# A change to a kernel

A Trainium2 kernel in Tile. Each change is traced through the code before it is run; then its result is given, and at the end why.

## The inputs

From the reference program:

~~~python
D_MODEL = 2048
BATCH = 1
SEQ = 128
DEPTH = 1
DEC_BATCH = 1
DEC_SEQ = 512
PAST_LEN = 128
EPS = 1e-6
GRID_W = 64
NA_HEAD_DIM = 64
NA_W = D_MODEL // 2
NA_HEADS = NA_W // NA_HEAD_DIM
NA_KH = 8
NA_KW = 16
ATTN_BLOCK = 128
SSM_HEADDIM = 64
SSM_W = D_MODEL // 2
SSM_HEADS = SSM_W // SSM_HEADDIM
SSM_GROUPS = 4
SSM_STATE = 128
SSM_CONV = 3
SSM_CHUNK = 128
CONV_CH = SSM_W + 2 * SSM_GROUPS * SSM_STATE
SGU_W = D_MODEL // 2
SGU_GROUPS = 8
SGU_CHUNK = 128
N_IN = 4 * NA_W + CONV_CH + SSM_W + 2 * SSM_HEADS + 3 * SGU_W + 3 * D_MODEL
kernel_name = 'hybrid_na_ssd_sgu_diffusion_step'
_first_inputs = setup_inputs
_narrow_inputs = setup_inputs
~~~

The reference program's inputs, by name, type and shape:

~~~text
x_prompt: float32 [1, 128, 2048]
x_sample: float32 [1, 512, 2048]
c: float32 [1, 2048]
cache_k: float32 [1, 1, 128, 16, 64]
cache_v: float32 [1, 1, 128, 16, 64]
state_ssm_fwd: float32 [1, 1, 16, 64, 128]
state_ssm_bwd: float32 [1, 1, 16, 64, 128]
c_ctx: float32 [2048]
w_mod: float32 [1, 2048, 6144]
b_mod: float32 [1, 6144]
g_pre: float32 [1, 2048]
g_post: float32 [1, 2048]
w_in: float32 [1, 2048, 16416]
rpb: float32 [1, 16, 15, 31]
conv_w: float32 [1, 2048, 3]
conv_b: float32 [1, 2048]
dt_bias: float32 [1, 2, 16]
a_log: float32 [1, 2, 16]
d_skip: float32 [1, 16]
g_ssm: float32 [1, 1024]
w_s: float32 [1, 8, 128, 128]
b_s: float32 [1, 8, 128]
g_sgu: float32 [1, 1024]
w_br_a: float32 [1, 1024, 2048]
w_br_b: float32 [1, 1024, 2048]
w_br_c: float32 [1, 1024, 2048]
w_out: float32 [1, 2048, 2048]
~~~

## The kernel

This version passes the check below. Parts that the changes do not touch are left out, as marked.

~~~python
from contextlib import ExitStack
import concourse.bass as bass
import concourse.tile as tile
from concourse import mybir
from concourse._compat import with_exitstack
F32 = mybir.dt.float32
F32R = mybir.dt.float32r
AF = mybir.ActivationFunctionType
ALU = mybir.AluOpType
PSUM = bass.MemoryType.PSUM
DRAM = bass.MemoryType.DRAM
P = 128
D = 2048
KD = 16
T = 640
NCH = 5
EPS = 1e-6
NEG = -1.0e30
HALF = 320
# ... lines 20 to 22 left out
PC_BMOD, PC_GPRE, PC_CB, PC_CW, PC_GSSM, PC_GSGU, PC_DSK, PC_DTB, PC_ALOG, PC_GPOST = 0, 48, 64, 80, 128, 136, 144, 152, 184, 216
PC_N = 232
NT_Q, NT_K, NT_V, NT_GA, NT_X, NT_B, NT_C, NT_Z, NT_U, NT_GC, NT_GM = 0, 8, 16, 24, 32, 40, 44, 48, 56, 64, 72
WS = (0, 8, 24, 32)
@with_exitstack
def hybrid_step(ctx: ExitStack, tc: tile.TileContext, a: dict, o: dict):
    nc = tc.nc
    V, S, G, TE = nc.vector, nc.scalar, nc.gpsimd, nc.tensor
    const = ctx.enter_context(tc.tile_pool(name="const", bufs=1))
    hp = ctx.enter_context(tc.tile_pool(name="h", bufs=1))
    wring = ctx.enter_context(tc.tile_pool(name="wring", bufs=3))
    dram = ctx.enter_context(tc.tile_pool(name="dram", bufs=1, space=DRAM))
    psum = {}
# ... lines 36 to 41 left out
    sl_dram = {b: dram.tile([P, 8, T], F32, name=f"sl_{b}") for b in "ab"}
    acum_d = dram.tile([2, 16, T], F32, name="acum_d")
    rstd_d = dram.tile([NCH, P], F32, name="rstd_d")
    gate_d = dram.tile([2, KD, P], F32, name="gate_d")
    cm = const.tile([P, 2, P], F32, name="cm")
    ident, ones = cm[:, 0, :], cm[:, 1, :]
    pc = const.tile([P, PC_N], F32, name="pc")
    mhalf = const.tile([P, NCH], F32, name="mhalf")
    V.memset(mhalf, -0.5)
    ssq = const.tile([P, T], F32, name="ssq")
    V.memset(ssq, 0.0)
    gp = ctx.enter_context(tc.tile_pool(name="gp", bufs=1))
    keep_s = ExitStack()
    keep = keep_s.enter_context(tc.tile_pool(name="keep", bufs=1))
    masks = keep.tile([P, 4, P], F32, name="masks")
    tri_f, tri_b, str_f, str_b = (masks[:, i, :] for i in range(4))
    sel = keep.tile([P, 2], F32, name="sel")
    dt = keep.tile([P, 2, NCH, 16], F32, name="dt")
# ... lines 60 to 67 stand in the diff
        return hp.tile([P, T], dtype, tag=f"s{i}", name=nm)
    xT_n = [slot(k, F32, f"xn{k}") for k in range(KD)]
    h_hi = [slot(17 + k, F32R, f"hh{k}") for k in range(KD)]
    h_lo = [None] * KD
    MS = list(range(6, 14)) + list(range(25, 33))
    OS = list(range(17, 25)) + [16, 33] + list(range(6))
    def acc_tile():
        return psum["acc"].tile([P, 2, 512], F32, tag="acc", name="acc")
    turn = [0]
    def sm_tile(i=None):
        if i is None:
            i, turn[0] = turn[0], (turn[0] + 1) % 4
        return psum["sm"].tile([P, 512], F32, tag=f"sm{i}", name=f"sm{i}")
    def rsqrt(out, ss, scale):
        n = out.shape[1]
        V.tensor_scalar(out, ss, scale, EPS, op0=ALU.mult, op1=ALU.add)
        G.tensor_tensor(out, out, mhalf[:, :n], op=ALU.pow)
    def raw_tile():
        return wring.tile([P, 1024], F32, tag="wraw", name="wraw", bufs=5)
    def load_w(src, pool=None, tag="w", bufs=4, first=None, eng=V):
# ... lines 88 to 92 left out
        for k0 in range(0, nk, per):
# ... lines 94 to 99 left out
            rv = raw[:, k0 * ncol:k0 * ncol + n]
# ... lines 101 to 130 left out
    def fetch(upto):
        while len(fetched) < min(upto, len(wseq)):
# ... lines 133 to 147 left out
            s2 = spool["s"].tile([P, n * P], F32, tag="s", name="s2")
# ... lines 149 to 156 left out
            p2 = parts(a12, n)
            G.tensor_tensor(s2, a12, s2, op=ALU.subtract)
            p3 = parts(s2, n)
            fetched.append({1: p1, 2: p2, 3: p3, 4: p4, 5: p5, 6: p6, 7: p7})
# ... lines 161 to 167 left out
    def plain(n, banks):
        ws = take("plain", n)
        for k, (wh, wl) in enumerate(ws):
            for w, x, first, last in ((wh, h_hi, k == 0, False), (wh, h_lo, False, False),
                                      (wl, h_hi, False, k == KD - 1)):
                for s in range(2):
# ... lines 174 to 181 stand in the diff
        done = set()
        for i in seven:
            ps = bank[i][:, :HALF]
            n = len(ws[i])
            for k, ((wh, wl), (bh, bl)) in enumerate(zip(ws[i], B[i])):
# ... lines 187 to 189 left out
            done.add(i)
            if i == 1:
                S.copy(t1, ps)
            if i == 6:
                V.tensor_tensor(u2, bank[6][:, :HALF], t1, op=ALU.add)
            if i in (6, 7) and {6, 7} <= done:
                V.tensor_tensor(u3, bank[7][:, :HALF], u2, op=ALU.add)
            if i in (7, 5) and {6, 7, 5} <= done:
                V.tensor_tensor(c22, bank[5][:, :HALF], u3, op=ALU.add)
            if i in (7, 4) and {6, 7, 4} <= done:
                V.tensor_tensor(c21, u3, bank[4][:, :HALF], op=ALU.subtract)
# ... lines 201 to 210 stand in the diff
        n = src.shape[2]
        nk = 1024 // n
        for k0 in range(0, KD, nk):
            wm = pool.tile([P, nk, n], F32, tag="wm", name="wm", bufs=wbufs)
            nc.sync.dma_start(out=wm, in_=src[:, k0:k0 + nk, :])
            for k in range(k0, k0 + nk):
                q = k % 4
                TE.matmul(ps[32 * q:32 * q + 32, :n], cs[:, k, :], wm[:, k - k0, :],
                          start=(k < 4), stop=(k >= KD - 4), tile_position=(0, 32 * q))
# ... lines 220 to 224 left out
    psx = ExitStack()
    ps0 = psx.enter_context(tc.tile_pool(name="ps0", bufs=1, space=PSUM))
# ... lines 227 to 229 left out
    xp = st.enter_context(tc.tile_pool(name="xp", bufs=3))
    wmp = st.enter_context(tc.tile_pool(name="wm", bufs=2))
# ... lines 232 to 234 left out
    S.activation(cth, csf, AF.Tanh, scale=0.5)
    V.scalar_tensor_tensor(out=csf, in0=cth, scalar=1.0, in1=csf, op0=ALU.add, op1=ALU.mult)
    V.tensor_scalar_mul(csf, csf, 0.5)
    for t in range(NCH):
# ... lines 239 to 249 left out
        rs = xp.tile([P, 1], F32, tag="rs", name="rs")
        V.reduce_sum(rs, ss, axis=mybir.AxisListType.X)
# ... lines 252 to 262 left out
    v_ps = [ps_tile(f"v{t}") for t in range(NCH)]
# ... lines 264 to 274 left out
    for k in range(KD + 2):
# ... lines 276 to 282 left out
        if 1 <= k <= KD:
# ... lines 284 to 293 left out
            for g, sl in enumerate((slice(0, P), slice(P, T))):
                V.tensor_scalar(hf[:, sl], hf[:, sl], mc[:, 1, g:g + 1],
                                mc[:, 0, g:g + 1], op0=ALU.mult, op1=ALU.add)
            nc.sync.dma_start(out=h_dram[:, i, :], in_=hf)
            S.copy(h_hi[i], hf)
            V.tensor_sub(h_lo[i], hf, h_hi[i].bitcast(F32))
        if k >= 2:
# ... lines 301 to 303 left out
            for w, x, first, last in ((uh, h_hi, i == 0, False), (uh, h_lo, False, False), (ul, h_hi, False, i == KD - 1)):
                for s in range(2):
                    TE.matmul(u_ps[s][:, :HALF], w, x[i][:, s * HALF:(s + 1) * HALF], start=first, stop=last)
    st.close()
    with ExitStack() as ph:
        vcp = ph.enter_context(tc.tile_pool(name="vc", bufs=1))
        vc = vcp.tile([P, NCH, 1024], F32, name="vc")
        for t in range(NCH):
            (S.copy if t % 2 else V.tensor_copy)(vc[:, t, 0:512], v_ps[t])
# ... lines 313 to 324 stand in the diff
                        for t in range(NCH):
                            tk = slice(t * P, (t + 1) * P)
                            TE.matmul(v_ps[t][:, :272], h_hi[k][:, tk], wh, start=(k == 0), stop=False)
                            TE.matmul(v_ps[t][:, :272], h_hi[k][:, tk], wl, start=False, stop=False)
                            TE.matmul(v_ps[t][:, :272], h_lo[k][:, tk], wh, start=False, stop=(k == KD - 1))
                nv = 272 if blk == 0 else 240
                for t in range(NCH):
                    (S.copy if t % 2 else V.tensor_copy)(vc[:, t, 512 + 272 * blk:512 + 272 * blk + nv], v_ps[t][:, :nv])
                    if blk == 1:
                        V.tensor_copy(dt_raw[:, t, :], v_ps[t][:, 240:272])
# ... lines 335 to 348 stand in the diff
                st6 = sg.tile([P, 2, 6], F32, tag="st6", name="st6")
                for i in range(2):
                    V.bn_stats(out=st6[:, i, :], in_=vc[:, t, i * 512:(i + 1) * 512])
                mv = sg.tile([P, 2], F32, tag="mv", name="mv")
                V.bn_aggr(out=mv, in_=st6)
                rs = sg.tile([P, 1], F32, tag="rs", name="rs")
                rsqrt(rs, mv[:, 1:2], 1.0)
                V.tensor_scalar(vc[:, t, :], vc[:, t, :], mv[:, 0:1], rs, op0=ALU.subtract, op1=ALU.mult)
            for g in range(8):
                vs1, vs2 = sm_tile(), sm_tile()
                for c in range(NCH):
                    dst = vs1[:, :P] if c == 0 else vs2[:, (c - 1) * P:c * P]
                    TE.matmul(dst, vc[:, c, g * P:(g + 1) * P], ws_t[:, g, :], start=True, stop=True)
                vs = sg.tile([P, T], F32, tag="vs", name="vs")
                gs = pc[:, PC_GSGU + g:PC_GSGU + g + 1]
                V.scalar_tensor_tensor(out=vs[:, :P], in0=vs1[:, :P], scalar=gs, in1=bs_h[:, g, :],
                                       op0=ALU.mult, op1=ALU.add)
# ... lines 366 to 370 left out
        with ExitStack() as st:
            sb = st.enter_context(tc.tile_pool(name="dtp", bufs=1))
            NS = 160
# ... lines 374 to 377 left out
            xr, ab, e, z, z2, sr = (scr[:, NS * i:NS * (i + 1)].rearrange("p (d c h) -> p d c h", d=2, c=NCH)
# ... lines 379 to 414 left out
            for c in range(NCH):
                ps = sm_tile()
                ac = scr[:, 1664 + 32 * c:1696 + 32 * c]
# ... lines 418 to 423 left out
    spool["s"] = cv_s.enter_context(tc.tile_pool(name="sring", bufs=2))
# ... lines 425 to 433 left out
    def post_conv(t, x):
        xq = xpad
        S.copy(xq[:, 1:129], x[0][:, 0:128])
        S.copy(xq[:, 131:323], x[0][:, 128:320])
        S.copy(xq[:, 323:643], x[1])
        y = cvp.tile([P, 642], F32, tag="cvy", name="cvy")
        cw = cwh[:, 16 + 3 * t:16 + 3 * t + 3]
        V.tensor_scalar(y, xq[:, 1:643], cw[:, 1:2], cwh[:, t:t + 1], op0=ALU.mult, op1=ALU.add)
        V.scalar_tensor_tensor(out=y, in0=xq[:, 0:642], scalar=cw[:, 0:1], in1=y, op0=ALU.mult, op1=ALU.add)
        V.scalar_tensor_tensor(out=y, in0=xq[:, 2:644], scalar=cw[:, 2:3], in1=y, op0=ALU.mult, op1=ALU.add)
        r = gp.tile([P, 642], F32, tag="raw", name="cv")
        S.activation(r, y, AF.Tanh)
        V.scalar_tensor_tensor(out=r, in0=r, scalar=1.0, in1=y, op0=ALU.add, op1=ALU.mult)
        nc.sync.dma_start(out=cv_dram[:, t, :P], in_=r[:, :P])
        nc.sync.dma_start(out=cv_dram[:, t, P:], in_=r[:, 130:642])
# ... lines 449 to 452 left out
    def silu_of(x):
        sg = gp.tile([P, T], F32, tag="sg", name="sg")
# ... lines 455 to 464 left out
        G.tensor_tensor(t, t, silu_of(gc), op=ALU.mult)
# ... lines 466 to 468 left out
    def post_gate(b, d, x):
        sg = gp.tile([P, T], F32, tag="sg", name="sg")
# ... lines 471 to 473 left out
    def post_kqv(i, x):
        scale = 0.125 if i >= 16 else 1.0
        t = gp.tile([P, T], F32, tag="sg" if i % 2 else "raw", name="kqv")
# ... lines 477 to 499 left out
    def tmp_g(i):
        return gp.tile([P, HALF], F32, tag=f"u{i}", name=f"u{i}")
    def make_t(k):
        if k % 2:
            sa, sb = slot(15, F32, "ta"), slot(14, F32, "tb")
# ... lines 505 to 507 left out
        else:
            sa = gp.tile([P, T], F32, tag="c2", name="ta")
            nc.sync.dma_start(out=sa, in_=h_dram[:, k, :])
            b21, b22 = [gp.tile([P, HALF], F32, tag=x, name=x) for x in (("u0", "u1"), ("u2", "c1"))[k // 2 % 2]]
# ... lines 512 to 514 left out
        V.tensor_tensor(b12, b12, b11, op=ALU.subtract)
        V.tensor_tensor(b22, b22, b12, op=ALU.subtract)
        V.tensor_tensor(b21, b22, b21, op=ALU.subtract)
# ... lines 518 to 521 left out
    def make_t3(k):
        sa = slot((14, 15)[k // 2 % 2], F32, "tc") if k % 2 else gp.tile([P, T], F32, tag="c2", name="tc")
        b12, b22 = sa[:, H1], sa[:, H2]
        nc.sync.dma_start(out=b12, in_=h_dram[:, k, H2])
        nc.sync.dma_start(out=b22, in_=h_dram[:, k + 8, H2])
# ... lines 527 to 540 stand in the diff
            u = hv
        else:
            post_c(g, u, hv)
        for k in range(i * 8 // len(fill), (i + 1) * 8 // len(fill)):
# ... lines 545 to 555 left out
    def out_g():
        c2 = gp.tile([P, T], F32, tag="c2", name="c2")
        return gp.tile([P, HALF], F32, tag="c1", name="c1"), c2[:, H1], c2[:, H2]
# ... lines 559 to 563 left out
    for n, job in enumerate(rest):
        if n == len(rest) - 1:
            for k, tag in enumerate(("cvy", "bt0", "xpad")):
# ... lines 567 to 573 left out
    for k in range(8):
        if k >= 3:
            tag = ("cvy", "bt0", "xpad")[k % 3]
            oc[k] = cvp.tile([P, 644 if tag == "xpad" else T], F32, tag=tag, name="oc")[:, :T]
# ... lines 578 to 583 stand in the diff
    def operands(br, load):
        out = []
        for k in range(8):
            hl = (slot(OS[2 * k], F32R, f"oh{k}"), slot(OS[2 * k + 1], F32R, f"ol{k}"))
            split_to(hl, load(k))
            out.append(hl)
        branch[br] = out
    def o_tile(br, k):
# ... lines 592 to 599 stand in the diff
        for k, ((wh, wl), (oh, ol)) in enumerate(zip(ws, branch["abc"[b]])):
            for w, x, first, last in ((wh, oh, k == 0, False), (wh, ol, False, False), (wl, oh, False, k == 7)):
                for s in range(2):
                    TE.matmul(ac[:, s, :HALF], w, x[:, s * HALF:(s + 1) * HALF], start=first, stop=last)
        if b == 2:
            merged[d] = slot(MS[d], F32, f"m{d}")
        dst = merged[d] if b == 2 else gt
        V.tensor_tensor(two(dst), two(gt), ac[:, :, :HALF], op=ALU.mult)
        if b < 2:
            G.tensor_tensor(merged[d], merged[d], gt, op=ALU.add)
    todo = []
    def fill_br(n):
# ... lines 612 to 618 stand in the diff
        def conv_tile(t, r):
            nc.sync.dma_start(out=r, in_=cv_dram[:, t, :])
            return r
        def to_tok(src, pool, tag):
            r = pool.tile([P, NCH, P], F32, tag=tag, name="tok_" + tag)
            ac = acc_tile()
            for c in range(NCH):
                dst = ac[:, 0, :P] if c == 0 else ac[:, 1, (c - 1) * P:c * P]
# ... lines 627 to 640 stand in the diff
            c1, c2 = ac[:, 0, :], ac[:, 1, :]
            for c in range(NCH):
                sl = slice(c * P, (c + 1) * P)
                dst = c1[:, :P] if c == 0 else c2[:, (c - 1) * P:c * P]
                TE.matmul(dst, Bt[:, sl], Ct[:, sl], start=True, stop=True)
            for d, m in enumerate((tri_f, tri_b)):
                V.tensor_tensor(cbm[d][:, 0, :], c1[:, :P], m, op=ALU.mult)
                V.tensor_tensor(cbm[d][:, 1:, :], c2.rearrange("p (c q) -> p c q", c=4),
                                m.unsqueeze(1).to_broadcast([P, 4, P]), op=ALU.mult)
            for hpair in range(2):
# ... lines 651 to 657 stand in the diff
                for dst, w in ((xw, wst), (xd, dt)):
                    for d in range(2):
                        G.tensor_tensor(by_head(dst[d]), x_tok.rearrange("p c (e q) -> p c e q", e=2),
                                        w[:, d, :, hs].unsqueeze(3).to_broadcast([P, NCH, 2, 64]), op=ALU.mult)
                As, Ms = [], []
                for e in range(2):
                    h = 2 * t + e
                    A = sb.tile([P, 2, T], F32, tag=f"A{h % 4}", name="A")
                    nc.sync.dma_start(out=A, in_=acum_d[:, h, :].unsqueeze(0).to_broadcast([P, 2, T]))
                    E = [sb.tile([P, T], F32, tag=f"E{h % 4}{d}", name=f"E{d}") if h % 4 < 2 else
                         slot(MS[9 + 2 * (h % 4 - 2) + d], F32, f"E{d}") for d in range(2)]
                    for d in range(2):
# ... lines 670 to 693 stand in the diff
                        TE.matmul(sp[:, i * P:(i + 1) * P], b_tok[:, c, :], xc[:, c, :], start=True, stop=True)
                    TE.matmul(sp[:, 384:512], xc[:, 0, :], b_tok[:, 0, :], start=True, stop=True)
                    for i in range(3):
                        c, cn = order[i], order[i + 1]
                        for e in range(2):
                            es = slice(64 * e, 64 * e + 64)
                            V.scalar_tensor_tensor(out=hd[:, cn - 1, es], in0=hd[:, c - 1, es],
                                                   scalar=cdec[:, d, c, 2 * t + e:2 * t + e + 1],
                                                   in1=sp[:, i * P + 64 * e:i * P + 64 * e + 64],
                                                   op0=ALU.mult, op1=ALU.add)
                    so = s2.tile([P, P], F32, tag="so", name="so")
                    S.copy(so, sp[:, 384:512])
                    nc.scalar.dma_start(out=o["new_state_fwd" if d == 0 else "new_state_bwd"][t * P:(t + 1) * P, :], in_=so)
                    hst.append(hd)
                yp, ys = sm_tile(2), sm_tile(3)
                for c in range(NCH):
                    for d in range(2):
                        for e in range(2):
                            es = slice(64 * e, 64 * e + 64)
                            dst = yp[es, :P] if c == 0 else ys[es, (c - 1) * P:c * P]
                            TE.matmul(dst, chunks(xd[d])[:, c, es], Ms[e][d][:, c * P:(c + 1) * P], start=(d == 0),
                                      stop=(c == 0 and d == 1), tile_position=(0, 64 * e))
                    if c:
                        for d in range(2):
                            for e in range(2):
                                es = slice(64 * e, 64 * e + 64)
# ... lines 720 to 739 stand in the diff
        rcol = const.tile([P, NCH], F32, name="rcol")
        rsqrt(rcol, ps[:, 0:2 * NCH].rearrange("p (c two) -> p c two", two=2)[:, :, 0], 1.0 / 1024)
        ps = sm_tile()
        TE.transpose(ps[:NCH, :P], rcol, ident)
        rrow = gp.tile([NCH, P], F32, tag="c1", name="rrow")
        V.tensor_copy(rrow, ps[:NCH, :P])
        nc.sync.dma_start(out=rstd_d, in_=rrow)
        nc.sync.dma_start(out=ssq, in_=rstd_d.rearrange("c p -> (c p)").unsqueeze(0).to_broadcast([P, T]))
        fill_br(KD)
    def o_norm(k):
        t = o_tile("b", k)
        V.scalar_tensor_tensor(out=t, in0=t, scalar=pc[:, PC_GSSM + k:PC_GSSM + k + 1], in1=ssq,
                               op0=ALU.mult, op1=ALU.mult)
        return t
    operands("b", o_norm)
    todo += [(1, d) for d in range(KD)]
# ... lines 756 to 778 stand in the diff
            sm = at.tile([P, 1], F32, tag="sum", name="sum", bufs=4)
# ... lines 780 to 824 stand in the diff
            TE.transpose(ps[:, :P], kT[:, :P], ident)
            ko = at.tile([P, P], F32, tag="ko", name="ko")
            V.tensor_copy(ko, ps[:, :P])
            nc.sync.dma_start(out=o["new_cache_k"][:, cs_], in_=ko)
            vT = kqv(8 + j, "vT")
            vk = at.tile([P, 8, P], F32, tag="vk", name="vk")
            for half in range(2):
                ps = sm_tile(3)
                for i in range(4):
                    n = 4 * half + i
                    src = vT[:, :P] if n == 0 else loc(vT, 8 * (n - 1), 16)
                    TE.transpose(ps[:, i * P:(i + 1) * P], src, ident)
# ... lines 837 to 842 stand in the diff
            for e in range(2):
                es = slice(64 * e, 64 * e + 64)
                TE.matmul(qk[e][:, :P], qT[es, :P], kT[es, :P], start=True, stop=True)
            for e in range(2):
                mx = at.tile([P, 1], F32, tag="mx", name="mx", bufs=4)
                V.reduce_max(mx, qk[e][:, :P], axis=mybir.AxisListType.X)
                s = at.tile([P, 384], F32, tag="s", name="s", bufs=4)
                V.tensor_copy(s[:, :P], qk[e][:, :P])
                softmax(s[:, :P], P, mx)
                ps = sm_tile(1)
                TE.transpose(ps[:, :P], s[:, :P], ident)
                S.copy(pts[:, e, :P], ps[:, :P])
            op = sm_tile(2)
            for e in range(2):
                es = slice(64 * e, 64 * e + 64)
                TE.matmul(op[es, :P], vk[:, 0, es], pts[:, e, :P], start=True, stop=True, tile_position=(0, 64 * e))
            V.tensor_copy(oT[:, :P], op[:, :P])
            op = sm_tile(2)
            for b in range(4):
                ws = WS[b]
                pts = at.tile([P, 2, 384], F32, tag="pt", name="pt")
                qk = [sm_tile(0), sm_tile(3)]
                for i in range(2):
                    for e in range(2):
                        es = slice(64 * e, 64 * e + 64)
                        qb = loc(qT, 16 * b, 16)[es]
                        if i == 0:
                            TE.matmul(qk[e][:, :256], qb, loc(kT, ws, 32)[es], start=True, stop=True)
                        else:
                            TE.matmul(qk[e][:, 256:384], qb, kc[es, j, :], start=True, stop=True)
# ... lines 873 to 879 stand in the diff
                    for i in range(3):
                        TE.transpose(ps[:, i * P:(i + 1) * P], s[:, i * P:(i + 1) * P], ident)
                    S.copy(pts[:, e, :], ps[:, :384])
                for i in range(3):
                    for e in range(2):
                        es = slice(64 * e, 64 * e + 64)
                        vv = cv[:, j * P + 64 * e:j * P + 64 * e + 64] if i == 2 else vk[:, 1 + ws // 8 + 2 * i, es]
                        TE.matmul(op[es, b * P:(b + 1) * P], vv, pts[:, e, i * P:(i + 1) * P],
# ... lines 888 to 909 stand in the diff
    for k in range(8):
        t = pa.tile([P, T], F32, name=f"oa{k}")
        nc.sync.dma_start(out=t, in_=o_dram["a"][:, k, :])
        branch["a"].append((pa.tile([P, T], F32R, name=f"oah{k}"), pa.tile([P, T], F32R, name=f"oal{k}")))
        split_to(branch["a"][k], t)
    fill_br(KD)
    m_hi, m_lo = [None] * KD, [None] * KD
    for d in range(KD):
        br_tile(0, d)
        if d < 8:
            m_hi[d], m_lo[d] = slot(OS[2 * d], F32R, f"mh{d}"), slot(OS[2 * d + 1], F32R, f"ml{d}")
            split_to((m_hi[d], m_lo[d]), merged[d], G if d in MG else V)
    pas.close()
    p2s.close()
    keep_s.close()
    tp = ctx.enter_context(tc.tile_pool(name="tp2", bufs=1))
    for d in range(8, KD):
        m_hi[d], m_lo[d] = tslot(24 + 2 * (d - 8), F32R, f"mh{d}"), tslot(25 + 2 * (d - 8), F32R, f"ml{d}")
        split_to((m_hi[d], m_lo[d]), merged[d], G if d in MG else V)
    yp = ctx.enter_context(tc.tile_pool(name="y", bufs=1))
    ya = {}
    ssy = [yp.tile([P, 4], F32, name=f"ssy{t}") for t in range(NCH)]
# ... lines 932 to 934 left out
    for t in range(3):
        if t < 2:
            pieces = [tslot(16 + 4 * t + m, F32, f"xr{t}{m}") for m in range(4)]
        else:
            pieces = [gp.tile([P, T], F32, tag=g, name=f"xr{g}") for g in ("raw", "sg", "c2")]
            pieces.append(slot(14, F32, "xr3"))
# ... lines 941 to 953 stand in the diff
            TE.matmul(v_ps[t], m_hi[k][:, tk], wl, start=False, stop=False)
            TE.matmul(v_ps[t], m_lo[k][:, tk], wh, start=False, stop=(k == KD - 1))
        last = []
        for k0, nk in ([(0, 1)] + [(k, 2) for k in range(1, KD - 1, 2)] + [(KD - 1, 1)] if n == 3 else [(k, 2) for k in range(0, KD, 2)]):
            first = None
            if n == 3 and k0 == KD - 5:
                first = [[yp.tile([P, 512], F32R, name=f"{x}{i}_last", tag=f"{x}{i}_last") for x in "hl"] for i in range(2)]
            for jj, (wh, wl) in enumerate(load_w(a["w_out"][n, :, k0:k0 + nk, :], first=first)):
                if k0 + jj >= (KD - 5 if n == 3 else KD - 4):
                    last.append((k0 + jj, wh, wl))
# ... lines 964 to 969 stand in the diff
                for m in range(2):
                    nc.sync.dma_start(out=rt[m], in_=x_rows(t)[:, m * 1024:(m + 1) * 1024])
                xr.append([rt[m // 2][:, (m % 2) * 512:(m % 2) * 512 + 512] for m in range(4)])
        for t in range(NCH):
            for k, wh, wl in last:
                mm(k, t, wh, wl)
# ... lines 976 to 984 stand in the diff
            fin.append(rs)
            for f in {0: (), NCH - 1: (t - 1, t)}.get(t, (t - 1,)):
                dst = o["y_prompt"] if f == 0 else o["y_sample"][(f - 1) * P:f * P]
                for m in range(4):
                    if m == 1 or f < 3 and m == 2:
                        S.activation(ya[f, m], ya[f, m], AF.Copy, scale=fin[f])
                        G.tensor_tensor(xr[f][m], ya[f, m], xr[f][m], op=ALU.add)
                    else:
                        V.scalar_tensor_tensor(out=xr[f][m], in0=ya[f, m], scalar=fin[f], in1=xr[f][m],
                                               op0=ALU.mult, op1=ALU.add)
                    nc.sync.dma_start(out=dst[:, m * 512:(m + 1) * 512], in_=xr[f][m])
def _layout(i):
    import numpy as np
    f = np.float32
    c = {k: np.asarray(v) for k, v in i.items()}
# ... lines 1000 to 1006 left out
    wm = c["w_mod"][0].reshape(16, 128, 3, 2048)
    sc = wm[:, :, :2].reshape(16, 128, 2, 16, 128).transpose(3, 1, 0, 2, 4).reshape(16, 128, 16, 256)
    gt = wm[:, :, 2].reshape(16, 128, 8, 256).transpose(2, 1, 0, 3)
    r["w_ms"], r["w_mg"] = sc, gt
    r["w_br"] = np.stack([c[k][0].reshape(8, 128, 16, 128).transpose(2, 1, 0, 3)
                          for k in ("w_br_a", "w_br_b", "w_br_c")])
    r["w_out"] = c["w_out"][0].reshape(16, 128, 4, 512).transpose(2, 1, 0, 3)
    r["x_prompt"] = c["x_prompt"][0]
    r["x_sample"] = c["x_sample"][0]
    ct = np.zeros((128, 16, 32), f)
    ct[:, :, 0] = c["c_ctx"].reshape(16, 128).T
    ct[:, :, 1] = c["c"][0].reshape(16, 128).T
    r["cT"] = ct
    ch = lambda v, n: v.reshape(n, 128).T
    r["pc"] = np.concatenate([
        ch(c["b_mod"][0], 48), ch(c["g_pre"][0], 16), ch(c["conv_b"][0], 16),
        c["conv_w"][0].reshape(16, 128, 3).transpose(1, 0, 2).reshape(128, 48),
# ... lines 1024 to 1040 stand in the diff
    sel = np.zeros((128, 2), f)
# ... lines 1042 to 1052 stand in the diff
         ("new_state_fwd", (1024, 128), (1, 1, 16, 64, 128)), ("new_state_bwd", (1024, 128), (1, 1, 16, 64, 128))]
def kernel(**inputs):
    import concourse.bacc as _bacc
    from concourse.bass_utils import run_bass_kernel_spmd as _run
# ... lines 1057 to 1061 left out
    for name, shape, _ in _OUTS:
# ... lines 1063 to 1066 left out
    return tuple(r.results[0][f"out_{name}"].reshape(full) for name, _, full in _OUTS)
~~~

## The check

Each version is built for the chip and then run in the instruction-level simulator with its race detector on. The run must end, and the outputs must be finite and agree with the reference within bounds. A version can fail by a data race, a semaphore race, a deadlock, NaN or inf, wrong values, a read of memory that it has not written, or a refusal by the build. The simulator fills memory that was never written with NaN and refuses most reads of bytes that still belong to an earlier tile. Tile gives a tile its slot at its first write; tiles of one tag take their slots in the order in which the code first writes them, while other ready work may be reordered; a deadlock over slots is found when the kernel is built.

## Change 1, to the kernel above

~~~diff
--- before.py
+++ after.py
@@ -60,8 +60,8 @@
     acum = keep.tile([P, 2, NCH, 16], F32, name="acum")
     cdec = keep.tile([P, 2, NCH, 16], F32, name="cdec")
     wst = keep.tile([P, 2, NCH, 16], F32, name="wst")
-    cs = keep.tile([P, KD, 32], F32, name="cs")
-    gcol = keep.tile([P, 2, KD], F32, name="gcol")
+    cs = const.tile([P, KD, 32], F32, name="cs")
+    gcol = const.tile([P, 2, KD], F32, name="gcol")
     cv_s = ExitStack()
     cvp = cv_s.enter_context(tc.tile_pool(name="cvp", bufs=1))
     def slot(i, dtype, nm):
@@ -174,8 +174,8 @@
                     TE.matmul(banks[s][:, :HALF], w, x[k][:, s * HALF:(s + 1) * HALF], start=first, stop=last)
     def pair(job, B, tmp, out, seven=(1, 6, 7, 5, 4, 2, 3)):
         ws = take(*job)
-        ac = acc_tile()
-        bank = {1: ac[:, 0, :], 5: ac[:, 1, :], 6: sm_tile(), 7: sm_tile(), 4: sm_tile()}
+        ac = two_banks()
+        bank = {1: ac[0], 5: ac[1], 6: sm_tile(), 7: sm_tile(), 4: sm_tile()}
         bank[2], bank[3] = bank[1], bank[5]
         t1, u2, u3 = (tmp(i) for i in range(3))
         c12, c21, c22 = out()
@@ -201,10 +201,8 @@
             if i == 3:
                 V.tensor_tensor(c12, bank[5][:, :HALF], u2, op=ALU.add)
         return [bank[1][:, :HALF], c12], [c21, c22]
-    def proj(n):
-        acc = acc_tile()
-        plain(n, (acc[:, 0, :], acc[:, 1, :]))
-        return acc[:, :, :HALF]
+    def two_banks():
+        return [psum["ab"].tile([P, 512], F32, tag=x, name="acc" + x) for x in "ab"]
     def two(t):
         return t.rearrange("p (s n) -> p s n", s=2)
     def wm_block(pool, src, ps, wbufs):
@@ -313,12 +311,12 @@
         for s in range(2):
             S.copy(bt0[:, s * HALF:(s + 1) * HALF], u_ps[s][:, :HALF])
         psx.close()
-        psum["acc"] = ctx.enter_context(tc.tile_pool(name="acc", bufs=2, space=PSUM))
         psum["sm"] = ctx.enter_context(tc.tile_pool(name="sm", bufs=1, space=PSUM))
+        psab = ExitStack()
+        psum["ab"] = psab.enter_context(tc.tile_pool(name="ab", bufs=2, space=PSUM))
         with ExitStack() as st:
             for blk in range(2):
-                va = [acc_tile(), acc_tile()]
-                v_ps = [va[0][:, 0, :], va[0][:, 1, :], va[1][:, 0, :], va[1][:, 1, :], sm_tile(0)]
+                v_ps = two_banks() + two_banks() + [sm_tile(0)]
                 for k0 in range(0, KD, 2):
                     for j, (wh, wl) in enumerate(load_w(a["w_v1"][blk, :, k0:k0 + 2, :])):
                         k = k0 + j
@@ -335,14 +333,8 @@
         with ExitStack() as st:
             sg = st.enter_context(tc.tile_pool(name="sgu", bufs=2))
             sg1 = st.enter_context(tc.tile_pool(name="sgu1", bufs=1))
-            ws_n = sg1.tile([P, 8, P], F32, name="ws_n")
-            nc.sync.dma_start(out=ws_n, in_=a["w_s"].rearrange("g p q -> p g q"))
             ws_t = sg1.tile([P, 8, P], F32, name="ws_t")
-            for g4 in range(2):
-                ps = sm_tile()
-                for j in range(4):
-                    TE.transpose(ps[:, j * P:(j + 1) * P], ws_n[:, 4 * g4 + j, :], ident)
-                S.copy(ws_t[:, 4 * g4:4 * g4 + 4, :], ps.rearrange("p (k c) -> p k c", k=4))
+            nc.sync.dma_start(out=ws_t, in_=a["w_s"])
             bs_h = sg1.tile([P, 8, P], F32, name="bs_h")
             nc.sync.dma_start(out=bs_h, in_=a["b_s"].unsqueeze(0).to_broadcast([P, 8, P]))
             for t in range(NCH):
@@ -527,14 +519,13 @@
         V.tensor_tensor(b22, b22, b12, op=ALU.subtract)
         split_to((h_hi[k][:, H2], h_lo[k][:, H2]), b22)
     post_conv(8, halves(bt0))
-    ac = acc_tile()
-    plain(NT_C, (ac[:, 0, :], ac[:, 1, :]))
-    post_conv(12, [ac[:, 0, :HALF], ac[:, 1, :HALF]])
+    ac = two_banks()
+    plain(NT_C, ac)
+    post_conv(12, [b[:, :HALF] for b in ac])
     fill = [(n + g, g) for g in range(NF) for n in (NT_U, NT_GC)]
     u = None
     for i, (n, g) in enumerate(fill):
-        ac = acc_tile()
-        banks = (ac[:, 0, :], ac[:, 1, :])
+        banks = two_banks()
         plain(n, banks)
         hv = [b[:, :HALF] for b in banks]
         if i % 2 == 0:
@@ -578,6 +569,8 @@
             nc.sync.dma_start(out=oc[k], in_=o_dram["c"][:, k, :])
         split_to(branch["c"][k], oc[k])
     cv_s.close()
+    psab.close()
+    psum["acc"] = ctx.enter_context(tc.tile_pool(name="acc", bufs=2, space=PSUM))
     merged = [None] * KD
     p2s = ExitStack()
     p2 = p2s.enter_context(tc.tile_pool(name="p2", bufs=1))
@@ -592,8 +585,10 @@
         t = p2.tile([P, T], F32, tag="ost", name="ost", bufs=2)
         nc.sync.dma_start(out=t, in_=o_dram[br][:, k, :])
         return t
+    def gate_ring(name):
+        return p2.tile([P, T], F32, tag="gt", name=name, bufs=2)
     def br_tile(b, d):
-        gt = p2.tile([P, T], F32, tag="gt", name="gt", bufs=2)
+        gt = gate_ring("gt")
         nc.sync.dma_start(out=gt, in_=g_dram[b, d])
         ws = take("br", b, d)
         ac = acc_tile()
@@ -612,7 +607,7 @@
         for _ in range(min(n, len(todo))):
             br_tile(*todo.pop(0))
     todo += [(2, d) for d in range(KD)]
-    fill_br(3)
+    fill_br(2)
     with ExitStack() as ph:
         sb = ph.enter_context(tc.tile_pool(name="ssd", bufs=1))
         s2 = ph.enter_context(tc.tile_pool(name="ssd2", bufs=2))
@@ -627,14 +622,14 @@
                 TE.transpose(dst, src[:, c * P:(c + 1) * P], ident)
             V.tensor_copy(r[:, 0, :], ac[:, 0, :P])
             S.copy(r[:, 1:, :], ac[:, 1, :].rearrange("p (c q) -> p c q", c=4))
-            return r, ac
+            return r
         def chunks(t):
             return t.rearrange("p (c q) -> p c q", c=NCH)
         def by_head(t):
             return t.rearrange("p (c e q) -> p c e q", c=NCH, e=2)
         for g in range(4):
             Bt = conv_tile(8 + g, slot(14, F32, "Bt"))
-            b_tok, _ = to_tok(Bt, sb, "btok")
+            b_tok = to_tok(Bt, sb, "btok")
             Ct = conv_tile(12 + g, s2.tile([P, T], F32, tag="Ct", name="Ct"))
             cbm = [s2.tile([P, NCH, P], F32, tag=f"cb{d}", name=f"cb{d}") for d in range(2)]
             ac = acc_tile()
@@ -651,7 +646,7 @@
                 t = 2 * g + hpair
                 hs = slice(2 * t, 2 * t + 2)
                 xT = conv_tile(t, s2.tile([P, T], F32, tag="xT", name="xT"))
-                x_tok, ac = to_tok(xT, s2, "xtok")
+                x_tok = to_tok(xT, s2, "xtok")
                 xd = [slot(MS[14 + d], F32, f"xd{d}") if t % 2 else sb.tile([P, T], F32, tag=f"xd{d}", name=f"xd{d}")
                       for d in range(2)]
                 xw = [slot((15, MS[13])[d], F32, f"xw{d}") for d in range(2)]
@@ -670,24 +665,18 @@
                         for c in range(NCH):
                             S.activation(E[d][:, c * P:(c + 1) * P], A[:, d, c * P:(c + 1) * P], AF.Relu,
                                          bias=acum[:, d, c, h:h + 1], scale=-1.0)
-                    V.tensor_tensor(E[0], E[0], E[1], op=ALU.add)
-                    S.activation(E[0], E[0], AF.Exp, scale=-1.0)
-                    for d in (1, 0):
-                        V.tensor_tensor(chunks(E[d]), chunks(E[0]), cbm[d], op=ALU.mult)
+                    for d in range(2):
+                        S.activation(E[d], E[d], AF.Exp, scale=-1.0)
+                        V.tensor_tensor(chunks(E[d]), chunks(E[d]), cbm[d], op=ALU.mult)
                     S.activation(A[:, :, P:], A[:, :, P:], AF.Exp)
                     V.tensor_tensor(A[:, :, P:], A[:, :, P:], Ct[:, P:].unsqueeze(1).to_broadcast([P, 2, 512]), op=ALU.mult)
                     As.append(A)
                     Ms.append(E)
                 hst = []
-                h0p = ac[:, 0, P:3 * P]
-                for d in range(2):
-                    h0 = sb.tile([P, P], F32, tag="h0", name="h0")
-                    nc.sync.dma_start(out=h0, in_=a["state_f" if d == 0 else "state_b"][t * P:(t + 1) * P, :])
-                    TE.transpose(h0p[:, d * P:(d + 1) * P], h0, ident)
                 for d in range(2):
                     hd = sb.tile([P, 4, P], F32, tag=f"hst{d}", name=f"hst{d}")
                     order = (1, 2, 3, 4) if d == 0 else (4, 3, 2, 1)
-                    S.copy(hd[:, order[0] - 1, :], h0p[:, d * P:(d + 1) * P])
+                    nc.sync.dma_start(out=hd[:, order[0] - 1, :], in_=a["state_f" if d == 0 else "state_b"][:, t * P:(t + 1) * P])
                     sp = sm_tile(d)
                     xc = chunks(xw[d])
                     for i, c in enumerate(order[:3]):
@@ -720,20 +709,19 @@
                                 TE.matmul(ys[es, (c - 1) * P:c * P], hst[d][:, c - 1, es],
                                           As[e][:, d, c * P:(c + 1) * P], start=False, stop=(d == 1),
                                           tile_position=(0, 64 * e))
+                fill_br(2 if 0 < t < 6 else 0)
                 dsk = pc[:, PC_DSK + t:PC_DSK + t + 1]
                 y2 = gp.tile([P, T], F32, tag=("raw", "sg")[t % 2], name="y2")
                 V.scalar_tensor_tensor(out=y2[:, :P], in0=xT[:, :P], scalar=dsk, in1=yp[:, :P],
                                        op0=ALU.mult, op1=ALU.add)
                 V.scalar_tensor_tensor(out=y2[:, P:], in0=xT[:, P:], scalar=dsk, in1=ys,
                                        op0=ALU.mult, op1=ALU.add)
-                zs = gp.tile([P, T], F32, tag="c2", name="zs")
+                zs = gate_ring("zs")
                 nc.sync.dma_start(out=zs, in_=sl_dram["b"][:, t, :])
                 G.tensor_tensor(y2, y2, zs, op=ALU.mult)
                 nc.sync.dma_start(out=o_dram["b"][:, t, :], in_=y2)
-                G.tensor_tensor(zs, y2, y2, op=ALU.mult)
+                S.activation(zs, y2, AF.Square)
                 G.tensor_tensor(ssq, ssq, zs, op=ALU.add)
-                if t < 5:
-                    fill_br(1)
         ps = sm_tile()
         for c in range(NCH):
             TE.matmul(ps[:, 2 * c:2 * c + 2], ssq[:, c * P:(c + 1) * P], ones[:, :2], start=True, stop=True)
@@ -756,23 +744,10 @@
     with ExitStack() as ph:
         at = ph.enter_context(tc.tile_pool(name="att", bufs=2))
         a1 = ph.enter_context(tc.tile_pool(name="att1", bufs=1))
-        ck = raw_tile()
         cv = a1.tile([P, 1024], F32, name="cv")
-        nc.sync.dma_start(out=ck, in_=a["cache_k"])
         nc.sync.dma_start(out=cv, in_=a["cache_v"])
         kc = a1.tile([P, 8, P], F32, name="kc")
-        for half in range(2):
-            ps = sm_tile(3)
-            for i in range(4):
-                TE.transpose(ps[:, i * P:(i + 1) * P], ck[:, (4 * half + i) * P:(4 * half + i + 1) * P], ident)
-            V.tensor_copy(kc[:, 4 * half:4 * half + 4, :], ps.rearrange("p (k c) -> p k c", k=4))
-        mk = a1.tile([P, 3, 32], F32, name="mk")
-        nc.sync.dma_start(out=mk, in_=a["amask"])
-        bias = []
-        for i in range(4):
-            b_ = a1.tile([P, 3, 384], F32, name=f"bias{i}")
-            G.memset(b_, 0.0)
-            bias.append(b_)
+        nc.sync.dma_start(out=kc, in_=a["cache_k"])
         def softmax(s, n, mx):
             nm = at.tile([P, 1], F32, tag="nm", name="nm", bufs=4)
             V.tensor_scalar_mul(nm, mx, -1.0)
@@ -780,45 +755,16 @@
             S.activation(s, s, AF.Exp, bias=nm, accum_out=sm)
             rc = at.tile([P, 1], F32, tag="rc", name="rc", bufs=4)
             V.reciprocal(rc, sm)
-            V.tensor_scalar_mul(s, s, rc)
+            S.activation(s, s, AF.Copy, scale=rc)
         def kqv(i, tag):
             t = at.tile([P, T], F32, tag=tag, name=tag)
             nc.sync.dma_start(out=t, in_=kqv_dram[:, i, :])
             return t
         def loc(t, col, n):
             return t[:, P + 8 * col:P + 8 * (col + n)]
-        def mod_gate():
-            for j in range(8):
-                ga = gp.tile([P, T], F32, tag="c2", name="ga")[:, :512].rearrange("p (g n) -> p g n", g=2)
-                for k in range(KD):
-                    w0 = gp.tile([P, HALF], F32, tag=f"u{k % 3}", name="wmg")[:, :256]
-                    nc.sync.dma_start(out=w0, in_=a["w_mg"][j, :, k, :])
-                    if k == 0:
-                        V.tensor_scalar_mul(ga[:, 0, :], w0, cs[:, 0, 0:1])
-                        S.activation(ga[:, 1, :], w0, AF.Copy, scale=cs[:, 0, 1:2])
-                    else:
-                        V.scalar_tensor_tensor(out=ga[:, 0, :], in0=w0, scalar=cs[:, k, 0:1], in1=ga[:, 0, :],
-                                               op0=ALU.mult, op1=ALU.add)
-                        S.activation(w0, w0, AF.Copy, scale=cs[:, k, 1:2])
-                        G.tensor_tensor(ga[:, 1, :], ga[:, 1, :], w0, op=ALU.add)
-                    yield
-                ps = sm_tile(3)
-                for g in range(2):
-                    for m in range(2):
-                        TE.matmul(ps[:, 4 * g + 2 * m:4 * g + 2 * m + 2], ga[:, g, m * P:(m + 1) * P], ones[:, :2], start=True, stop=True)
-                V.tensor_copy(gcol[:, :, 2 * j:2 * j + 2], ps[:, 0:8].rearrange("p (g m two) -> p g m two", g=2, m=2)[:, :, :, 0])
-        mg = mod_gate()
         for j in range(8):
-            rp = a1.tile([P, 2, 504], F32, tag="rp", name="rp")
-            nc.sync.dma_start(out=rp, in_=a["rpb_s"][:, 2 * j:2 * j + 2, :])
-            bj = bias[2 * (j % 2):2 * (j % 2) + 2]
-            for e in range(2):
-                rv = rp[:, e, :].rearrange("p (r c) -> p r c", r=8)
-                for ci, x0 in enumerate((16, 8, 0)):
-                    for d in range(4):
-                        G.tensor_tensor(bj[e][:, ci, 64 * d:64 * d + 64].rearrange("p (r c) -> p r c", r=8),
-                                        rv[:, :, x0 + 8 * d:x0 + 8 * d + 8],
-                                        mk[:, ci, 8 * d:8 * d + 8].unsqueeze(1).to_broadcast([P, 8, 8]), op=ALU.add)
+            bj = at.tile([P, 2, 3, 384], F32, tag="bias", name="bias")
+            nc.sync.dma_start(out=bj, in_=a["bias"][:, 2 * j:2 * j + 2])
             cs_ = slice(j * P, (j + 1) * P)
             kT = kqv(j, "kT")
             ps = sm_tile(3)
@@ -837,6 +783,7 @@
                 (S.copy if half else V.tensor_copy)(vk[:, 4 * half:4 * half + 4, :], ps.rearrange("p (k c) -> p k c", k=4))
             nc.sync.dma_start(out=o["new_cache_v"][:, cs_], in_=vk[:, 0, :])
             qT = kqv(16 + j, "qT")
+            fill_br(2)
             oT = slot(15, F32, "oT") if j % 2 else gp.tile([P, T], F32, tag="raw", name="oT")
             pts = at.tile([P, 2, 384], F32, tag="pt", name="pt")
             qk = [sm_tile(0), sm_tile(3)]
@@ -873,7 +820,7 @@
                 for e in range(2):
                     s = at.tile([P, 384], F32, tag="s", name="s", bufs=4)
                     mx = at.tile([P, 1], F32, tag="mx", name="mx", bufs=4)
-                    V.tensor_tensor_reduce(out=s, in0=qk[e][:, :384], in1=bj[e][:, (0, 1, 1, 2)[b], :], scale=1.0,
+                    V.tensor_tensor_reduce(out=s, in0=qk[e][:, :384], in1=bj[:, e, (0, 1, 1, 2)[b], :], scale=1.0,
                                            scalar=-3.0e38, op0=ALU.add, op1=ALU.max, accum_out=mx)
                     softmax(s, 384, mx)
                     ps = sm_tile(1)
@@ -888,22 +835,10 @@
                                   start=(i == 0), stop=(i == 2), tile_position=(0, 64 * e))
             V.tensor_copy(oT[:, P:].rearrange("p (r d c) -> p d r c", r=8, d=8),
                           op.rearrange("p (d r c) -> p d r c", d=8, r=8))
-            ga = gp.tile([P, T], F32, tag="sg", name="gas")
+            ga = gate_ring("gas")
             nc.sync.dma_start(out=ga, in_=sl_dram["a"][:, j, :])
             G.tensor_tensor(oT, oT, ga, op=ALU.mult)
             nc.sync.dma_start(out=o_dram["a"][:, j, :], in_=oT)
-            for _ in range(16):
-                next(mg, None)
-            fill_br(2 if j < 6 else 1)
-        for _ in mg:
-            pass
-        V.tensor_tensor(gcol, gcol, pc[:, PC_BMOD + 32:PC_BMOD + 48].unsqueeze(1).to_broadcast([P, 2, KD]), op=ALU.add)
-        V.tensor_tensor(gcol, gcol, pc[:, PC_GPOST:PC_GPOST + 16].unsqueeze(1).to_broadcast([P, 2, KD]), op=ALU.mult)
-        ps = sm_tile(3)
-        TE.transpose(ps[:32, :P], gcol.rearrange("p g n -> p (g n)"), ident)
-        grow = gp.tile([P, HALF], F32, tag="c1", name="grow")[:32, :P]
-        V.tensor_copy(grow, ps[:32, :P])
-        nc.sync.dma_start(out=gate_d.rearrange("g n p -> (g n) p"), in_=grow)
     pas = ExitStack()
     pa = pas.enter_context(tc.tile_pool(name="pa", bufs=1))
     branch["a"] = []
@@ -941,13 +876,53 @@
         xr.append([p_[:, :512] for p_ in pieces])
         for m in range(4):
             nc.sync.dma_start(out=xr[t][m], in_=x_rows(t)[:, m * 512:(m + 1) * 512])
+    gps = {}
+    def mod_gate():
+        for j in range(8):
+            ga = yp.tile([P, 2, 256], F32, tag="ga", name="ga")
+            for k in range(KD):
+                if k % 2 == 0:
+                    wm = yp.tile([P, 2, 256], F32, tag="wm", name="wm", bufs=2)
+                    nc.sync.dma_start(out=wm, in_=a["w_mg"][j, :, k:k + 2, :])
+                w0 = wm[:, k % 2, :]
+                if k == 0:
+                    V.tensor_scalar_mul(ga[:, 0, :], w0, cs[:, 0, 0:1])
+                    S.activation(ga[:, 1, :], w0, AF.Copy, scale=cs[:, 0, 1:2])
+                else:
+                    V.scalar_tensor_tensor(out=ga[:, 0, :], in0=w0, scalar=cs[:, k, 0:1], in1=ga[:, 0, :],
+                                           op0=ALU.mult, op1=ALU.add)
+                    S.activation(w0, w0, AF.Copy, scale=cs[:, k, 1:2])
+                    G.tensor_tensor(ga[:, 1, :], ga[:, 1, :], w0, op=ALU.add)
+                yield
+            ps = gps["bank"][:, 8 * j:8 * j + 8]
+            for g in range(2):
+                for m in range(2):
+                    TE.matmul(ps[:, 4 * g + 2 * m:4 * g + 2 * m + 2], ga[:, g, m * P:(m + 1) * P], ones[:, :2], start=True, stop=True)
+            V.tensor_copy(gcol[:, :, 2 * j:2 * j + 2], ps.rearrange("p (g m two) -> p g m two", g=2, m=2)[:, :, :, 0])
+    def gate_rows():
+        V.tensor_tensor(gcol, gcol, pc[:, PC_BMOD + 32:PC_BMOD + 48].unsqueeze(1).to_broadcast([P, 2, KD]), op=ALU.add)
+        V.tensor_tensor(gcol, gcol, pc[:, PC_GPOST:PC_GPOST + 16].unsqueeze(1).to_broadcast([P, 2, KD]), op=ALU.mult)
+        ps = gps["bank"][:, P:2 * P]
+        TE.transpose(ps[:32, :], gcol.rearrange("p g n -> p (g n)"), ident)
+        grow = gp.tile([P, HALF], F32, tag="c1", name="grow")[:32, :P]
+        V.tensor_copy(grow, ps[:32, :])
+        nc.sync.dma_start(out=gate_d.rearrange("g n p -> (g n) p"), in_=grow)
+        for n in range(4):
+            gb = yp.tile([P, 2, 512], F32, tag="gb", name="gb", bufs=2)
+            nc.sync.dma_start(out=gb, in_=gate_d.rearrange("g n p -> g (n p)")[:, n * 512:(n + 1) * 512].unsqueeze(0).to_broadcast([P, 2, 512]))
+            for t in range(NCH if n < 3 else 0):
+                V.tensor_tensor(ya[t, n], ya[t, n], gb[:, min(t, 1), :], op=ALU.mult)
+        return gb
+    mg = mod_gate()
     fin = []
     for n in range(4):
-        ns = slice(n * 512, (n + 1) * 512)
-        gb = yp.tile([P, 2, 512], F32, tag="gb", name="gb")
-        nc.sync.dma_start(out=gb, in_=gate_d.rearrange("g n p -> g (n p)")[:, ns].unsqueeze(0).to_broadcast([P, 2, 512]))
         ac = acc_tile()
         v_ps = [sm_tile(i) for i in range(4)] + [ac[:, 0, :]]
+        gps["bank"] = ac[:, 1, :]
+        if n == 3:
+            for _ in mg:
+                pass
+            gb = gate_rows()
         def mm(k, t, wh, wl):
             tk = slice(t * P, (t + 1) * P)
             TE.matmul(v_ps[t], m_hi[k][:, tk], wh, start=(k == 0), stop=False)
@@ -964,6 +939,8 @@
                     continue
                 for t in range(NCH):
                     mm(k0 + jj, t, wh, wl)
+            for _ in range(6):
+                next(mg, None)
         if n == 3:
             for t in (3, 4):
                 rt = [raw_tile() for _ in range(2)]
@@ -976,9 +953,10 @@
             i = n * NCH + t
             ya[t, n] = slot(MS[i], F32, f"y{i}")[:, :512] if n < 3 else v_ps[t]
             S.activation(ssq[:, :512], v_ps[t], AF.Square, accum_out=ssy[t][:, n:n + 1])
+            if n < 3:
+                V.tensor_copy(ya[t, n], v_ps[t])
+                continue
             V.tensor_tensor(ya[t, n], v_ps[t], gb[:, min(t, 1), :], op=ALU.mult)
-            if n < 3:
-                continue
             rs = yp.tile([P, 1], F32, name=f"rs{t}")
             V.reduce_sum(rs, ssy[t], axis=mybir.AxisListType.X)
             rsqrt(rs, rs, 1.0 / D)
@@ -1024,17 +1002,20 @@
         ch(c["g_ssm"][0], 8), ch(c["g_sgu"][0], 8), ch(np.repeat(c["d_skip"][0], 64), 8),
         np.broadcast_to(c["dt_bias"][0].reshape(1, 32), (128, 32)),
         np.broadcast_to(c["a_log"][0].reshape(1, 32), (128, 32)), ch(c["g_post"][0], 16)], 1)
-    r["w_s"] = c["w_s"][0]
+    r["w_s"] = c["w_s"][0].transpose(2, 0, 1)
     r["b_s"] = c["b_s"][0]
-    r["state_f"] = c["state_ssm_fwd"].reshape(1024, 128)
-    r["state_b"] = c["state_ssm_bwd"].reshape(1024, 128)
-    r["cache_k"] = c["cache_k"].reshape(128, 1024)
+    r["state_f"] = c["state_ssm_fwd"].reshape(1024, 128).T
+    r["state_b"] = c["state_ssm_bwd"].reshape(1024, 128).T
+    r["cache_k"] = c["cache_k"].reshape(128, 8, 128).transpose(2, 1, 0)
     r["cache_v"] = c["cache_v"].reshape(128, 1024)
     rp = np.zeros((16, 15, 63), f)
     rp[:, :, 16:47] = c["rpb"][0]
     rp = np.concatenate([rp.reshape(16, 945), np.zeros((16, 15), f)], 1)
-    r["rpb_s"] = np.stack([rp[:, (7 - y) * 63 + 15 - (8 * u + q):][:, :504]
-                           for u in range(2) for y in range(8) for q in range(8)])
+    rs = np.stack([rp[:, (7 - y) * 63 + 15 - (8 * u + q):][:, :504]
+                   for u in range(2) for y in range(8) for q in range(8)]).reshape(128, 16, 8, 63)
+    bias = np.zeros((128, 16, 3, 384), f)
+    for k, x0 in enumerate((16, 8, 0)):
+        bias[:, :, k, :256] = rs[..., x0:x0 + 32].reshape(128, 16, 8, 4, 8).transpose(0, 1, 3, 2, 4).reshape(128, 16, 256)
     idx = np.arange(128)
     r["masks"] = np.stack([np.eye(128), np.ones((128, 128)), idx[:, None] <= idx[None], idx[:, None] >= idx[None],
                            idx[:, None] > idx[None], idx[:, None] < idx[None]], 1).astype(f)
@@ -1042,11 +1023,13 @@
     sel[0::32, 0] = 1
     sel[1::32, 1] = 1
     r["sel"] = sel
-    am = np.full((16, 3, 32), NEG, f)
+    seen = np.zeros((16, 3, 32), bool)
     for q in range(16):
         for k, s0 in enumerate((max(q - 8, 0), q, min(8 + q, 16))):
-            am[q, k, s0:s0 + 16] = 0
-    r["amask"] = np.broadcast_to(am.reshape(2, 1, 8, 3, 32), (2, 8, 8, 3, 32)).reshape(128, 3, 32)
+            seen[q, k, s0:s0 + 16] = True
+    seen = np.broadcast_to(seen.reshape(2, 1, 8, 3, 4, 1, 8), (2, 8, 8, 3, 4, 8, 8)).reshape(128, 1, 3, 256)
+    bias[..., :256] = np.where(seen, bias[..., :256], NEG)
+    r["bias"] = bias
     return {k: np.ascontiguousarray(v, dtype=f) for k, v in r.items()}
 _OUTS = [("y_prompt", (128, 2048), (1, 128, 2048)), ("y_sample", (512, 2048), (1, 512, 2048)),
          ("new_cache_k", (128, 1024), (1, 1, 128, 16, 64)), ("new_cache_v", (128, 1024), (1, 1, 128, 16, 64)),
~~~

### Trace

1. The hunks in order.
- `cs` and `gcol` move from `keep` to `const`, adding 2048 + 128 bytes per partition there.
- `pair`, the C projection and the fill loop use `two_banks()`, PSUM tags `a` and `b` of pool `ab`. `proj` goes.
- Pool `acc` opens only after `psab.close()`.
- `v_ps` takes four `ab` banks plus `sm0`.
- `ws_t` is loaded by DMA, already transposed by the host.
- `gate_ring` shares tag `gt`, bufs 2, among `gt`, `zs` and `gas`.
- The first `fill_br(3)` becomes `fill_br(2)`. In the SSD loop `fill_br(1)` for `t < 5` becomes `fill_br(2 if 0 < t < 6 else 0)`.
- `to_tok` returns only `r`. Each `E[d]` gets its own Exp. The initial states are loaded directly into `hd`. The square moves to ScalarE.
- Attention: `kc` and `bias` come from the host, the normalising multiply moves to ScalarE, and `fill_br(2)` runs for each `j`.
- `mod_gate` moves to the output phase, in the second half of `ac`, with `gate_rows` before n = 3.
- `_layout` changes to match.

2. Do the PSUM banks still fit? `sm` has four tags of one bank, and `ab` has 2 tags x 2 bufs = 4 banks, which makes 8. After `psab.close()`, `acc` takes 2 bufs x 2 banks, again 8. In the fill loop the even trip keeps `u = hv` in one pair while the odd trip fills the second, and `post_c(g, u, hv)` consumes both. Two buffers per tag suffice. Whether left-out lines still call `proj` or `acc_tile` before `acc` opens is not printed.

3. Does `ws_t` hold the same matrix? The old transposes gave `ws_t[q, g, p] = w_s[g, p, q]`. The host's `transpose(2, 0, 1)` gives axes (q, g, p). Equal, and the DMA writes it before the first matmul.

4. Do the states and the cache keep their orientation? `state_f` is now (128, 1024), so `[:, t * P:(t + 1) * P]` is the [state, channel] block that `h0p` held. `cache_k` reshaped to (token, j, ch) and transposed (2, 1, 0) is (ch, j, token), which is what `kc[es, j, :]` reads.

5. Which tiles does the new `fill_br` count produce inside the SSD phase? `todo` starts as `[(2, d) for d in range(KD)]`, and `fill_br` pops from the front.
- Start: d = 0, 1.
- t = 0: none.
- t = 1: d = 2, 3. t = 2: d = 4, 5. t = 3: d = 6, 7.
- t = 4: d = 8, 9. t = 5: d = 10, 11.
- t = 6, 7: none.
The four left over are popped by `fill_br(KD)`. The weight order by `take("br", b, d)` is unchanged, as the pops stay in sequence. Before the change the count was 3 + 5 = 8, so d reached only 7 inside this phase.

6. Where do these tiles live? For b = 2, `merged[d] = slot(MS[d], F32, f"m{d}")`, in pool `hp`, bufs 1, tag `s{i}`. `MS = list(range(6, 14)) + list(range(25, 33))`, so MS[8] = 25, MS[9] = 26, MS[10] = 27, MS[11] = 28, MS[12] = 29, MS[13] = 30.

7. Does the SSD phase use any of those slots itself? `E` is in `sb` when `h % 4 < 2`, and otherwise `slot(MS[9 + 2 * (h % 4 - 2) + d], F32, f"E{d}")`. With `h = 2 * t + e`:
- t = 4: h = 8, 9, h % 4 = 0, 1, in `sb`.
- t = 5: h = 10 gives MS[9] and MS[10]; h = 11 gives MS[11] and MS[12].
- t = 7: h = 14, 15 give the same four.
`xd` at odd t takes MS[14], MS[15], and `xw` takes slot 15 and MS[13]. These do not meet d ≤ 11, but the `E` slots do.

8. Tag `s26`, run in code order. At t = 1 and t = 3, `E[0]` is written and read and can be released. At t = 4, `br_tile(2, 9)` makes `merged[9]` and first writes it with `V.tensor_tensor(two(dst), two(gt), ac[:, :, :HALF], op=ALU.mult)`. At t = 5 a new `E[0]` for h = 10 asks for `s26`, its first write being the Relu activation. With one slot, that write must follow the release of `merged[9]`.

9. Can `merged[9]` be released before then? Its later accessors are `G.tensor_tensor(merged[d], merged[d], gt, op=ALU.add)` in `br_tile(1, 9)` and `br_tile(0, 9)`, and `split_to((m_hi[d], m_lo[d]), merged[d], ...)` at the end. `br_tile(1, 9)` adds a `gt` multiplied by matmuls over `branch["b"]`. That comes from `operands("b", o_norm)`, which scales by `ssq`, which sums `zs` of every t, t = 5 included. The y of t = 5 comes from `Ms[e][d]`, the very `E` that waits for the slot. The ring is: E at t = 5 → release of `merged[9]` → `br_tile(1, 9)` → `o_norm` → `ssq` → y of t = 5 → E at t = 5.

10. Could reordering open it? First writes of one tag follow the code, so `E` cannot pass `merged[9]`, and the next accessors of `merged[9]` depend on `E` through data. No schedule breaks the ring. The t = 7 tiles meet `merged[9..11]` in the same way.

11. Is the per-direction Exp sound? The old form exponentiated the sum of the two Relu terms and masked afterwards. The new one masks `exp(-relu(acum - A))` by `cbm[d]` per direction, and on each mask's kept side the other direction's Relu term is expected to be zero. The `acum` lines are left out, so that is not proved. `S.activation(zs, y2, AF.Square)` reads and writes SBUF, legal for ScalarE.

12. Attention: `todo` holds 16 entries for b = 1 and `fill_br(2)` over 8 trips takes all 16. SSD temporaries no longer claim MS slots there. The `bias` tile is 2 x 3 x 384 x 4 = 9216 bytes, twice, against four removed `bias{i}` of 4608, plus `rp` and `mk`, so growth is small.

13. `mod_gate` needs 8 x 16 = 128 yields. Each n < 3 gives 8 load groups x 6 = 48 steps, 144 in all, so it ends before n = 3. `gcol` and `cs` are in `const`, so `keep_s.close()` leaves them alive. `ga` and `wm` are SBUF operands for the GpSimd add, and the Trainium skill's rule that GpSimd cannot touch PSUM is kept.

14. Weighing: the matrices, PSUM bank totals and output phase show no printed fault. The slot ring on `s26` is certain on every schedule and is met when slots are assigned at build time, before any value exists. The forecast is a deadlock over slots.

Verdict before the run: it deadlocks (chance of passing: 4 in 100).

### Result

The version deadlocked.

~~~text
DeadlockException: Deadlock detected!
Tile ost_20643 (needed by I-20644, InstDMACopy from kernel.py::586) is waiting for a slot of tag 'ost' (without tag= or offset=, a tile's tag is its name) of pool 'p2' (bufs=2); all of that tag's slots are held by ost_20629, ost_20636.
Tile A_20239 (needed by I-20240, InstDMACopy from kernel.py::661) is waiting for a slot of tag 'A2' of pool 'ssd' (bufs=1); all of that tag's slots are held by A_19812.
Tile A_20259 (needed by I-20260, InstDMACopy from kernel.py::661) is waiting for a slot of tag 'A3' of pool 'ssd' (bufs=1); all of that tag's slots are held by A_19832.
Tile xr3_24793 (needed by I-24797, InstDMACopy from kernel.py::878) is waiting for a slot of tag 's14' of pool 'h' (bufs=1); all of that tag's slots are held by Bt_20057.
Tile hst0_20141 (needed by I-20142, InstDMACopy from kernel.py::679) is waiting for a slot of tag 'hst0' (without tag= or offset=, a tile's tag is its name) of pool 'ssd' (bufs=1); all of that tag's slots are held by hst0_19852.
Tile hst1_20157 (needed by I-20158, InstDMACopy from kernel.py::679) is waiting for a slot of tag 'hst1' (without tag= or offset=, a tile's tag is its name) of pool 'ssd' (bufs=1); all of that tag's slots are held by hst1_19868.
Tile xT_20220 (needed by I-20221, InstDMACopy from kernel.py::615) is waiting for a slot of tag 'xT' (without tag= or offset=, a tile's tag is its name) of pool 'ssd2' (bufs=2); all of that tag's slots are held by xT_19793, xT_20082.
Tile E0_19814 (needed by I-19816, InstActivation from kernel.py::666) is waiting for a slot of tag 's26' of pool 'h' (bufs=1); all of that tag's slots are held by m9_19782.
Tile zs_20051 (needed by I-20052, InstDMACopy from kernel.py::720) is waiting for a slot of tag 'gt' of pool 'p2' (bufs=2); all of that tag's slots are held by gt_19922, gt_19985.
[cut]
~~~

## Trying a fix

Steps 5 to 9 found it: `E0_19814` is the t = 5, h = 10 tile and waits for `s26`, held by `m9_19782`, which step 8 places at t = 4. The pops before the last `E` must end by d = 8; moving `E` elsewhere would need unproved space.

~~~diff
--- before.py
+++ after.py
@@ -710,5 +710,5 @@
                                           As[e][:, d, c * P:(c + 1) * P], start=False, stop=(d == 1),
                                           tile_position=(0, 64 * e))
-                fill_br(2 if 0 < t < 6 else 0)
+                fill_br(2 if 0 < t < 4 else 0)
                 dsk = pc[:, PC_DSK + t:PC_DSK + t + 1]
                 y2 = gp.tile([P, T], F32, tag=("raw", "sg")[t % 2], name="y2")
~~~

The SSD phase now pops 2 + 3 x 2 = 8 tiles, d = 0 to 7, in slots 6 to 13, which no SSD temporary uses. Slots 26 to 29 go to `merged` only after the last `E`, and `fill_br(KD)` takes the other eight in the same weight order. The pairs and their new place stay. Remaining risk is a second fault hidden so far: the output pool grows by 10240 bytes per partition plus the moved `cs` and `gcol`, and its left-out neighbours are unseen. Chance of passing: 85 in 100.

The patched version passed the check.

The run confirms the lower pop count; the patched version was not run on a chip. The patch cures the fault for the check by keeping m9 behind the last `E`. It gives up the pops at t = 4 and 5, so the phase makes 8 tiles, as before the change, instead of 12. One more, d = 8 in slot 25, would not meet an `E`. The run does not test the other hunks singly. `cs` and `gcol` stand in `const`, so of the growth that the try names, the output pool itself takes only the 10240 bytes.

## Why change 1 failed

The stated check gives one half of the rule: tiles of one tag are first written in code order. The other half is that Tile frees a slot only after all accessors of its holder. A holder of a one-buffer tag with any accessor that needs the waiting tile's result can therefore never let go. Before the change, 3 + 5 = 8 tiles ended at d = 7, in slot 13, short of `MS[9]`, where the `E` tiles begin.

On a chip. The build stops while the instructions are being ordered, so no program exists and nothing reaches a chip.

The trace in hindsight. Steps 5 to 9 decided it: the pop count, the two uses of `MS[9]`, and the ring through `ssq`. One side remark is wrong: step 12 says that growth is small, but two `bias` buffers of 9216 bytes equal the four removed `bias{i}` of 4608, and `rp` and `mk` go as well, so these tiles shrink. The verdict does not rest on it.

Step 11 rested on left-out `acum` lines, and step 2 left open whether an unseen line calls `proj` or `acc_tile` early. The patched version keeps both changes, so its run settles them as far as the simulator goes. It also keeps the host layouts of steps 3 and 4 and the moved `mod_gate` of step 13.

To carry over. When a change raises the number of long-lived tiles made inside a loop, list the indices live at each trip. Compare their slots with those the loop's temporaries take from the same one-buffer list, then ask whether any accessor of the holder needs the waiting temporary's result.
